# A change to a kernel

A Trainium2 kernel in Tile for eight cores. Each change is traced through the code before it is run; then its result is given, and at the end why.

## The inputs

From the reference program:

~~~python
D_MODEL = 1024
BATCH = 1
SEQ = 1024
DEPTH = 2
N_MIXERS = 2
N_S5_LAYERS = (DEPTH + 1) // 2
N_ATTN_LAYERS = DEPTH // 2
N_META = 16
GRID_W = 64
HEAD_DIM = 64
N_Q_HEADS = D_MODEL // HEAD_DIM
N_KV_HEADS = N_Q_HEADS // 4
Q_PER_KV = N_Q_HEADS // N_KV_HEADS
QKV_WIDTH = (N_Q_HEADS + 2 * N_KV_HEADS) * HEAD_DIM
QUERY_BLOCK = 128
ROPE_THETA = 10000.0
ROPE_AXIS_DIM = HEAD_DIM // 2
QK_EPS = 1e-6
S5_GROUP_CH = 16
S5_GROUPS = D_MODEL // S5_GROUP_CH
S5_STATE = 64
S5_DT_MIN = 1e-3
S5_DT_MAX = 1e-1
D_FF = -(-8 * D_MODEL // (3 * 256)) * 256
LN_EPS = 1e-5
DEEPNORM_ALPHA = (2.0 * DEPTH) ** 0.25
DEEPNORM_BETA = (8.0 * DEPTH) ** -0.25
kernel_name = "hybrid_s5_gqa_deepnorm_encoder"
~~~

The reference program's inputs, by name, type and shape, before any split over the cores:

~~~text
x: bfloat16 [1, 1024, 1024]
meta_tokens: bfloat16 [16, 1024]
s5_lambda_re: bfloat16 [1, 2, 64, 64]
s5_lambda_im: bfloat16 [1, 2, 64, 64]
s5_log_dt: bfloat16 [1, 2, 64]
s5_b_re: bfloat16 [1, 2, 64, 64, 16]
s5_b_im: bfloat16 [1, 2, 64, 64, 16]
s5_c_re: bfloat16 [1, 2, 64, 16, 64]
s5_c_im: bfloat16 [1, 2, 64, 16, 64]
s5_d: bfloat16 [1, 1024]
s5_w_glu: bfloat16 [1, 1024, 1024]
s5_w_out: bfloat16 [1, 1024, 1024]
attn_w_qkv: bfloat16 [1, 1024, 1536]
attn_q_gain: bfloat16 [1, 64]
attn_k_gain: bfloat16 [1, 64]
attn_w_out: bfloat16 [1, 1024, 1024]
ffn_w_gate: bfloat16 [2, 1024, 2816]
ffn_w_up: bfloat16 [2, 1024, 2816]
ffn_w_down: bfloat16 [2, 2816, 1024]
ln_gain: bfloat16 [2, 2, 1024]
ln_bias: bfloat16 [2, 2, 1024]
~~~

## The kernel

This version passes the check below. Parts that the changes do not touch are left out, as marked.

~~~python
import contextlib
import math
import numpy as np
import concourse.bass as bass
import concourse.tile as tile
from concourse import mybir
from concourse.libnrt import PhysicalAddress, get_dma_mask_from_physical, logical_to_physical_core_id
F32 = mybir.dt.float32
I32 = mybir.dt.int32
BF = mybir.dt.bfloat16
FP = mybir.dt.float16
AF = mybir.ActivationFunctionType
ALU = mybir.AluOpType
AX = mybir.AxisListType
ENG = mybir.EngineType
LNEXP = "natural_log_exp_and_others"
ALL8 = ("core_a", "core_b", "hbm")
GROUPS = [list(range(8))]
D = 1024
NT = 130
ALPHA = float((2.0 * 2) ** 0.25)
MAGIC = 12582912.0
TWO_PI = 6.283185
LN_EPS = 1e-5
QK_EPS = 1e-6
NCH = 130
def input_shard_spec():
    return {
        "s5_lambda_re": (None, None, ALL8, None),
        "s5_lambda_im": (None, None, ALL8, None),
        "s5_log_dt": (None, None, ALL8),
        "s5_b_re": (None, None, ALL8, None, None),
        "s5_b_im": (None, None, ALL8, None, None),
        "s5_c_re": (None, None, ALL8, None, None),
        "s5_c_im": (None, None, ALL8, None, None),
        "s5_d": (None, ALL8),
    }
def _rope_table():
    rows = np.repeat(np.arange(16), 64).astype(np.float32)
    cols = np.tile(np.arange(64), 16).astype(np.float32)
    inv = (10000.0 ** (-np.arange(0, 32, 2, dtype=np.float32) / np.float32(32))).astype(np.float32)
    ar, ac = rows[:, None] * inv[None], cols[:, None] * inv[None]
    cos = np.concatenate([np.cos(ar), np.cos(ar), np.cos(ac), np.cos(ac)], 1)
    sin = np.concatenate([-np.sin(ar), np.sin(ar), -np.sin(ac), np.sin(ac)], 1)
    return np.concatenate([cos, sin], 1).astype(np.float32)
def _const_table():
    fwd_b, bwd_b = 7 - np.arange(8), np.arange(8)
    fwd_c, bwd_c = np.arange(9), 8 - np.arange(9)
    kk = np.stack([np.concatenate([fwd_b, fwd_c]), np.concatenate([bwd_b, bwd_c])])
    kk = np.repeat(kk[:, None, :], 4, 1).reshape(-1)
    row = np.concatenate([kk, np.arange(NCH)]).astype(np.float32)
    return np.concatenate([np.eye(128, dtype=np.float32), np.tile(row[None], (128, 1))], 1)
class K:
    pass
def kernel(tc, ins, outs):
    nc = tc.nc
    S = K()
    S.tc, S.nc, S.ins = tc, nc, ins
    consts = nc.inline_tensor(_const_table(), name="consts_tab")
    rope = nc.inline_tensor(_rope_table(), name="rope_tab")
    with (
        tc.sbuf_pool(name="wp", bufs=18) as wp,
        tc.sbuf_pool(name="cp", bufs=1) as cp,
        tc.manual_schedule(engines={ENG.Pool, ENG.Activation, ENG.DVE, ENG.PE, ENG.SP}),
        contextlib.ExitStack() as stack,
    ):
        S.wp, S.cp = wp, cp
        S.npp = 0
        def open_ps():
            S.npp += 1
            S.pst = contextlib.ExitStack()
            S.pp = S.pst.enter_context(tc.psum_pool(name="pp%d" % S.npp, bufs=8))
        def close_ps():
            S.pst.close()
        def ps(shape, dt=F32):
            return S.pp.tile(shape, dt, tag="ps", name="ps")
        def warm(n, p=None):
            p = ps([128, 512]) if p is None else p
            for _ in range(n):
                nc.tensor.matmul(p[:, 0:512], S.ones[:], S.wrm[:], start=True, stop=True, skip_group_check=True)
        S.ps, S.open_ps, S.close_ps, S.warm = ps, open_ps, close_ps, warm
        open_ps()
        stack.callback(close_ps)
        cst = cp.tile([128, 128 + 8 * 17 + NCH], F32, name="cst")
        s5 = K()
        s5.lam = cp.tile([8, 3, 128], BF, name="lam")
        s5.ldt = cp.tile([8, 2], BF, name="ldt")
# ... lines 88 to 94 left out
        xrow = cp.tile([128, D], BF, name="xrow")
        nc.sync.dma_start(out=xrow[:], in_=ins["x"][0, bass.ds(pid * 128, 128), :])
        mrow = cp.tile([2, D], BF, name="mrow")
        nc.sync.dma_start(out=mrow[:], in_=ins["meta_tokens"][bass.ds(pid * 2, 2), :])
        csr = cp.tile([128, 128], F32, name="csr")
        nc.sync.dma_start(out=csr[:], in_=rope[bass.ds(pid * 128, 128), :])
        lnr = cp.tile([64, 128], BF, name="lnr")
        nc.sync.dma_start(out=lnr[0:32, :], in_=ins["ln_gain"][:, :, :].rearrange("i j (n p) -> (i j n) p", p=128))
        nc.sync.dma_start(out=lnr[32:64, :], in_=ins["ln_bias"][:, :, :].rearrange("i j (n p) -> (i j n) p", p=128))
        qkg = cp.tile([128, 2, 64], BF, name="qkg")
        nc.sync.dma_start(out=qkg[:, 0, :], in_=ins["attn_q_gain"][0, :].partition_broadcast(128))
        nc.sync.dma_start(out=qkg[:, 1, :], in_=ins["attn_k_gain"][0, :].partition_broadcast(128))
        S.idf = cst[:, 0:128]
        idb = cp.tile([128, 128], BF, name="idb")
        idh = cp.tile([128, 128], FP, name="idh")
        def make_ident():
            nc.vector.tensor_copy(idb[:], S.idf)
            nc.vector.tensor_copy(idh[:], S.idf)
        S.make_ident = make_ident
        ones = cp.tile([128, 128], BF, name="ones")
        nc.gpsimd.memset(ones[:], 1.0 / D)
        S.wrm = cp.tile([128, 512], BF, name="wrm")
        nc.gpsimd.memset(S.wrm[:].bitcast(I32), 0)
        cb = cp.tile([128, 4], F32, name="cb")
# ... lines 119 to 121 left out
        nc.gpsimd.memset(cb[:, 3:4], LN_EPS / (ALPHA * ALPHA))
        S.cb, S.idb, S.idh, S.ones, S.cst = cb, idb, idh, ones, cst
        W = weight_stream(S)
        w_glu = [W.cols(ins["s5_w_glu"][0], 256 * i, 256) for i in range(4)]
        w_so = [W.cols(ins["s5_w_out"][0], 256 * i, 256) for i in range(4)]
        wg0, wu0 = [], []
        def gate_up0(a, b):
            for i in range(a, b):
                wg0.append(W.cols(ins["ffn_w_gate"][0], 256 * i, 256))
                wu0.append(W.cols(ins["ffn_w_up"][0], 256 * i, 256))
        gate_up0(0, 4)
        gT = s5_mixer(S, s5)
        gate = cp.tile([128, 8], BF, name="gate0")
        nc.sync.dma_start(out=gate[:], in_=gT[:, 0, 0:8])
        gate_up0(4, 11)
        S.lnp = cp.tile([128, 64], F32, name="lnp")
# ... lines 138 to 140 left out
        xT = cp.tile([128, 8, NT], F32, name="xT")
# ... lines 142 to 151 left out
        st3 = cp.tile([128, 2, 6], F32, name="st3")
        gp3 = stack.enter_context(tc.sbuf_pool(name="gp3", bufs=1))
        g3 = gp3.tile([128, 2, D], BF, name="g3")
        x3 = gp3.tile([128, D], FP, name="x3")
        h3f = gp3.tile([128, 8, 128], FP, name="h3f")
        with (
            tc.sbuf_pool(name="fmp", bufs=1) as fm,
            tc.sbuf_pool(name="atp", bufs=1) as ap,
        ):
            S.cp = fm
            def at(shape, dt, name, bufs=1):
                return ap.tile(shape, dt, name=name, tag=name, bufs=bufs)
            att = attn_setup(S, csr, qkg, at)
            S.warm(4)
            z = fm.tile([128, 8, NT], BF, name="z")
            for b in range(3):
# ... lines 168 to 172 left out
                th = fm.tile([128, 3, NT], FP, name="th", bufs=2)
# ... lines 174 to 176 left out
            def evict1(r, p, sl):
                nc.vector.scalar_tensor_tensor(r, p, 0.5, xT[:, sl], ALU.mult, ALU.add)
# ... lines 179 to 182 left out
            nc.scalar.preload_act_table_set(LNEXP)
            for i, (nm, l) in enumerate((("ln_gain", 1), ("ln_bias", 1))):
                nc.sync.dma_start(out=g3[:, i, :], in_=ins[nm][1, l, :].partition_broadcast(128))
            w_kv = [W.part(ins["attn_w_qkv"][0], 512 * i, 4, 1024, 512) for i in range(2)]
            w_q = [[W.part(ins["attn_w_qkv"][0], 512 * i, 4, 512 * j, 512) for i in range(2)] for j in range(2)]
            def evict2(r, p, sl):
                nc.vector.scalar_tensor_tensor(r, h1[:, sl], ALPHA, p, ALU.mult, ALU.add)
            h2 = proj_ln(S, lambda n, k: wd0[k // 2][:, k % 2, n * 128:(n + 1) * 128], hid, 22, evict2, 1)
            wg1, wu1, w_ao = [], [], []
            def later_weights():
                w_ao.extend(W.rows(ins["attn_w_out"][0], 256 * i, 2) for i in range(4))
                for i in range(11):
                    wg1.append(W.cols(ins["ffn_w_gate"][1], 256 * i, 256))
                    wu1.append(W.cols(ins["ffn_w_up"][1], 256 * i, 256))
            attention(S, att, at, x3, h3f, st3, h2, w_kv, w_q, w_ao, later_weights)
            wd1 = [W.rows(ins["ffn_w_down"][1], 256 * i, 2) for i in range(11)]
        with tc.sbuf_pool(name="fin", bufs=1) as fn:
            S.cp = fn
            oall = fn.tile([128, 4, 8, 256], BF, name="oall")
# ... lines 202 to 205 left out
            st4 = fn.tile([128, 2, 6], F32, name="st4")
            r4 = []
            for hf in range(2):
                p = ps([128, 512])
                for n in range(4):
                    nc.tensor.matmul(p[:, n * 128:(n + 1) * 128], h3f[:, hf * 4 + n, :], idh[:], start=(n == 0), stop=False, skip_group_check=True)
                for k in range(22):
                    nc.tensor.matmul(p[:], hid1[:, k, :], wd1[k // 2][:, k % 2, hf * 512:(hf + 1) * 512], start=False, stop=(k == 21), skip_group_check=True)
                nc.vector.bn_stats(st4[:, hf, :], p[:])
                r4.append(p)
            mv, nmr, rs = ln_scale(S, st4, 3)
            xo = fn.tile([128, D], FP, name="xo")
            ob = fn.tile([128, 4, 256], BF, name="ob")
# ... lines 219 to 223 left out
            with tc.collective(replica_groups=GROUPS, shared_outs=[oall[:]], sems=4) as cc:
                for arm in tc.SwitchCoreId([ENG.Pool], n=512):
                    rank = arm.logical % 8
                    to = logical_to_physical_core_id(arm.logical - rank, arm.node_id_4, trn_type="TRN2")
                    pa = PhysicalAddress.from_phys(to, node_id=arm.node_id_4)
                    mask = get_dma_mask_from_physical(arm.pa.phys, to)
                    for q in range(4):
                        cc.remote_dma(oall[:, q, rank], ob[:, q], remote_sem=cc.sems[q], pid=pa.pnc, routing_id=pa.rid, dma_engine_mask=mask)
                    if rank == 0:
                        total = sum(
# ... lines 234 to 240 left out
def weight_stream(S):
    nc, wp = S.nc, S.wp
    class Stream:
        def new(self):
            return wp.tile([128, 2048], BF, tag="w", name="w")
        def cols(self, w, c0, n):
            t = self.new()[:].rearrange("p (k c) -> p k c", k=8)
            nc.sync.dma_start(out=t, in_=w[:, c0:c0 + n].rearrange("(k p) c -> p k c", p=128))
            return t
        def rows(self, w, r0, nk):
            t = self.new()[:].rearrange("p (k c) -> p k c", k=nk)
            nc.sync.dma_start(out=t, in_=w[r0:r0 + 128 * nk, :].rearrange("(k p) c -> p k c", p=128))
            return t
        def part(self, w, r0, nk, c0, n):
            t = self.new()[:].rearrange("p (k c) -> p k c", k=nk)
            nc.sync.dma_start(out=t, in_=w[r0:r0 + 128 * nk, c0:c0 + n].rearrange("(k p) c -> p k c", p=128))
            return t
    return Stream()
def load_s5(S, s, pid):
    nc, ins, cp = S.nc, S.ins, S.cp
    s.xc = cp.tile([128, 8, 128], BF, name="xc")
    nc.sync.dma_start(out=s.xc[:], in_=ins["x"][0, :, bass.ds(pid * 128, 128)].rearrange("(j t) c -> j t c", t=8))
    s.xm = cp.tile([2, 8, 128], BF, name="xm")
    nc.sync.dma_start(out=s.xm[:], in_=ins["meta_tokens"][:, bass.ds(pid * 128, 128)].rearrange("(j t) c -> j t c", t=8))
    s.b = cp.tile([128, 2, 8, 16], BF, name="bload")
    for i, nm in enumerate(("s5_b_re", "s5_b_im")):
        nc.scalar.dma_start(out=s.b[:, i, :, :], in_=ins[nm][0].rearrange("d (gp g2) n c -> (g2 n) (d gp) c", g2=2))
    s.c = cp.tile([128, 2, 2, 2, 64], BF, name="cload")
    for i, nm in enumerate(("s5_c_re", "s5_c_im")):
        for dup in range(2):
            nc.sync.dma_start(out=s.c[:, i, :, dup, :], in_=ins[nm][0].rearrange("d g c n -> (g c) d n"))
    s.d = cp.tile([8, 16], BF, name="dload")
    nc.scalar.dma_start(out=s.d[:], in_=ins["s5_d"][0].rearrange("(g c) -> g c", c=16))
    return s
def s5_mixer(S, s):
    nc, tc, cp, ps = S.nc, S.tc, S.cp, S.ps
    V, A, G, T = nc.vector, nc.scalar, nc.gpsimd, nc.tensor
    gT = cp.tile([128, 8, NT], BF, name="gT")
    gs = cp.tile([128, 8, NT], BF, name="gs")
    with tc.sbuf_pool(name="s5p", bufs=1) as sp:
        def t(shape, dt, name, tag=None, bufs=1):
            return sp.tile(shape, dt, name=name, tag=tag or name, bufs=bufs)
# ... lines 283 to 300 left out
        lr, li, dt = (t([128, 8], F32, n) for n in ("lr", "li", "dt"))
        A.activation(dt[:], p[:, 2, :], AF.Exp)
        V.tensor_copy(lr[:], p[:, 0, :])
        V.tensor_copy(li[:], p[:, 1, :])
# ... lines 305 to 309 left out
        def bc(a, n):
            return a.unsqueeze(2).to_broadcast([128, 8, n])
        ke = t([128, 8, 17], F32, "ke")
        tt(ke[:], bc(ea[:], 17), kk, ALU.mult)
        mag = t([128, 8, 17], F32, "mag")
        m8 = t([128, 8], F32, "m8")
        A.activation(m8[:], ea[:], AF.Exp, scale=8.0)
        A.activation(mag[:], ke[:], AF.Exp)
        A.preload_act_table_set("trig_and_small")
        ts(r1[:], f1[:], MAGIC, MAGIC, ALU.add, ALU.subtract)
        tt(f1[:], f1[:], r1[:], ALU.subtract)
        def frac_steps(base, mult, shape, name):
            ang, rr = (t(shape, F32, name + x) for x in "ab")
            yield ang, rr
            eng = G if name == "jt" else V
            eng.tensor_tensor(ang[:], base, mult, ALU.mult)
            ts(rr[:], ang[:], MAGIC, MAGIC, ALU.add, ALU.subtract)
            yield
            eng.tensor_tensor(ang[:], ang[:], rr[:], ALU.subtract)
            ts(rr[:].bitcast(I32), ang[:].bitcast(I32), 0x7FFFFFFF, None, ALU.bitwise_and)
            yield
        fs = frac_steps(bc(f1[:], 17), kk, [128, 8, 17], "pt")
        pf, pa = next(fs)
        next(fs)
        next(fs)
        psn, pcs = t([128, 8, 17], F32, "psn"), t([128, 8, 17], F32, "pcs")
        A.activation(psn[:], pf[:], AF.Sin, scale=TWO_PI)
        A.activation(pcs[:], pa[:], AF.Sin, scale=-TWO_PI, bias=S.cb[:, 0:1])
        f8, r8 = t([128, 8], F32, "f8"), t([128, 8], F32, "r8")
        ts(f8[:], f1[:], 8.0, None, ALU.mult)
# ... lines 340 to 349 left out
        xmg = t([2, 8, 16, 8], BF, "xmg")
        A.copy(xmg[:], s.xm[:].rearrange("j s (g c) -> j g c s", c=16))
        bx = t([128, 2, 8, 16, 8], BF, "bx")
        for i in range(2):
# ... lines 354 to 390 left out
        dcol = t([128, 8], F32, "dcol")
        A.copy(dcol[:], p[:])
        dd = t([128, 8, 128], BF, "dd")
        for q in range(2):
            p = ps([128, 4, NCH], BF)
            for i in range(4):
                g = q * 4 + i
                T.transpose(p[:, i, 0:2], xmg[:, g].rearrange("j c s -> j (c s)"), S.idb[0:2, 0:2])
                T.transpose(p[:, i, 2:NCH], xg[:, g].rearrange("j c s -> j (c s)"), S.idb[:])
            A.copy(u[:, q * 4:q * 4 + 4, :], p[:])
        csb = t([128, 2, 8, 16], BF, "csb")
        for i in range(2):
# ... lines 403 to 409 left out
        for i, src in enumerate((prb, pib)):
            A.copy(prx[:, i], src[:].rearrange("p q k -> p (q k)").unsqueeze(2).to_broadcast([128, 72, 16]))
        m8t = t([128, 8, NCH], F32, "m8t")
        A.copy(m8t[:, :, 1:NCH], bc(m8[:], NCH - 1))
        def bq(a, n):
            return a.unsqueeze(2).to_broadcast([128, 8, 16, n])
        bw = t([128, 2, 8, 16, 8], BF, "bw")
        xs = [t([128, 8, 16, 8], BF, "bwx%d" % i, "bwx%d" % (i % 2)) for i in range(4)]
        ys = [t([128, 8, 9, 16], BF, "cwx%d" % i) for i in range(4)]
        def cmul(eng, o, i, j):
            eng.tensor_tensor(ys[o][:], prx[:, i].rearrange("p (q k) c -> p q k c", k=9), csb[:, j].unsqueeze(2).to_broadcast([128, 8, 9, 16]), ALU.mult)
        wt = t([128, 2, 8, 128], BF, "wt")
        wps = []
        def wtr(c):
            p = ps([128, 8, 128], BF)
            for q in range(8):
                T.transpose(p[:, q, :], bw[:, c, q].rearrange("p a b -> p (a b)"), S.idb[:])
            wps.append(p)
# ... lines 428 to 437 left out
        A.activation(tsn[:], jf[:], AF.Sin, scale=TWO_PI)
        A.copy(wt[:, 0], wps[0][:])
        A.activation(tcs[:], ja[:], AF.Sin, scale=-TWO_PI, bias=S.cb[:, 0:1])
        G.memset(m8t[:, :, 0:1], 0.0)
# ... lines 442 to 455 left out
        for d in range(2):
            vs = []
            for c in range(2):
                v = t([128, 4, NCH], BF, "v", "v", 4)
                for gq in range(2):
                    p = ps([128, 2, NCH])
                    for i in range(2):
                        gp = gq * 2 + i
                        for g2 in range(2):
                            g = gp * 2 + g2
                            rhs = u[:, g, :] if d == 0 else u[:, g, ::-1]
                            T.matmul(p[g2 * 64:g2 * 64 + 64, i, :], wt[:, c, d * 4 + gp, g2 * 64:g2 * 64 + 64], rhs, start=True, stop=True, skip_group_check=True)
                    A.copy(v[:, gq * 2:gq * 2 + 2, :], p[:])
                vs.append(v)
            vall.append(vs)
# ... lines 471 to 476 left out
        for d in range(2):
            vs = vall[d]
            sl = slice(d * 4, d * 4 + 4)
            for c in range(2):
# ... lines 481 to 487 left out
                tt(w[:, c, sl], x[:], y[:], ALU.subtract if c else ALU.add)
                if d == 0 and c == 0:
                    for g2 in range(2):
                        hs = slice(g2 * 64, g2 * 64 + 64)
                        tt(cw[hs, 1, :, :, g2, :], ys[2][hs], ys[3][hs], ALU.subtract)
                V.tensor_tensor_scan(ws[:, c, sl].rearrange("p q j -> p (q j)"), m8t[:, sl].rearrange("p q j -> p (q j)"), w[:, c, sl].rearrange("p q j -> p (q j)"), 0.0, ALU.mult, ALU.add)
            for i, (c, tab) in enumerate(((0, tcs), (1, tns), (1, tcs), (0, tsn))):
                o = pst[i]
                dst = o[:, 0:4, 2:132] if d == 0 else o[:, 4:8, 130:0:-1]
                (G if i == 3 or (d == 0 and i == 2) else V).tensor_tensor(dst, ws[:, c, sl], tab[:, sl], ALU.mult)
        for g in range(8):
            A.activation(dd[:, g], S.idb[:], AF.Copy, scale=dcol[:, g:g + 1])
        pq = [ps([128, 4, 8, 16]) for _ in range(2)]
        for c in range(2):
            for gp in range(4):
                for sidx in range(8):
                    for d in range(2):
                        for g2 in range(2):
# ... lines 506 to 510 left out
                            else:
                                rhs, o = cw[hs, c, q, 8 - sidx:9, g2, :], pq[g2][:, gp, 0:sidx + 1, :]
                            T.matmul(o, lhsT, rhs, start=(gp == 0 and sidx == 0 and c == 0 and d == 0), stop=False, skip_group_check=True)
        for gp in range(4):
            for g2 in range(2):
                T.matmul(pq[g2][:, gp].rearrange("p t c -> p c t"), S.idb[:], dd[:, gp * 2 + g2], start=False, stop=(gp == 3), skip_group_check=True)
        for g2 in range(2):
            A.copy(tp[:, :, g2, :, g2, :], pq[g2][:])
        gtok = gs[:, :, 0:128].rearrange("p s (j t) -> p t s j", t=8)
        gmet = gs[:, :, 128:NT].rearrange("p (j h) m -> p h j m", j=2)
        py = [ps([128, 2, NCH]) for _ in range(4)]
        yg = [t([128, 2, NCH], BF, "yg%d" % gp) for gp in range(4)]
        def yscan(gp, d):
            for k4 in range(4):
                for tg in range(2):
                    q = d * 4 + gp
                    k0 = tg * 4 + 1 - d
                    lhsT = cw[:, k4 // 2, q, k0:k0 + 4].rearrange("p k g c -> p (k g c)")
                    rhs = pst[k4][:, q, 1:131] if d == 0 else pst[k4][:, q, 2:132]
                    T.matmul(py[gp][:, tg, :], lhsT, rhs, start=(d == 0 and k4 == 0 and tg == 0), stop=(d == 1 and k4 == 3), skip_group_check=True)
        for gp in range(4):
            yscan(gp, 0)
        for gp in range(4):
            for g2 in range(2):
                for tg in range(2):
                    T.matmul(py[gp][:, tg, :], tp[:, gp, g2, tg * 4:tg * 4 + 4].rearrange("p k g c -> p (k g c)"), u[:, gp * 2 + g2, :], start=False, stop=False, skip_group_check=True)
        for gp in range(4):
            yscan(gp, 1)
            A.activation(yg[gp][:], py[gp][:], AF.Gelu)
            hs = slice(gp * 32, gp * 32 + 32)
            for i in range(4):
                src = yg[gp][i * 32:i * 32 + 32]
                (V.tensor_copy if i < 3 else A.copy)(gtok[hs, i::4], src[:, :, 2:NCH].rearrange("p a (s j) -> p a s j", s=8))
                G.tensor_copy(gmet[hs, i // 2::2, :, i % 2], src[:, :, 0:2])
        with tc.collective(replica_groups=GROUPS, shared_outs=[gT[:]], sems=1) as cc:
            (ra,) = cc.sems
            i1 = cc.remote_dma_broadcast_einops(gT[:], gs[:], remote_sem=ra, rearrange="R p S f -> S p R f")
            cc.wait_inc(ra, i1, acquire=[gT[:]])
    return gT
def proj_ln(S, wsel, src, nk, evict, idx):
    nc, cp, ps = S.nc, S.cp, S.ps
    V, A, T = nc.vector, nc.scalar, nc.tensor
    r = cp.tile([128, 8, NT], FP, name="rr", tag="rr", bufs=1)
    rq = cp.tile([128, 8, NT], BF, name="rq", tag="rq", bufs=1)
    st = ps([128, 2, NT])
    pieces = ((0, 3), (3, 6), (6, 7), (7, 8))
    def stats(a, b):
        for n in range(a, b):
            T.matmul(st[:, 0], S.ones[:], r[:, n], start=(n == 0), stop=(n == 7), skip_group_check=True)
            T.matmul(st[:, 1], S.ones[:], rq[:, n], start=False, stop=(n == 7), skip_group_check=True)
    for j, (a, b) in enumerate(pieces):
        p = ps([128, 3, NT])
# ... lines 563 to 569 left out
    stats(*pieces[-1])
    S.warm(9)
    msq = cp.tile([128, NT], F32, name="msq", tag="msq", bufs=1)
    var = cp.tile([128, NT], F32, name="var", tag="var", bufs=1)
    rs = cp.tile([128, NT], FP, name="rsd", tag="rsd", bufs=1)
    x = cp.tile([128, 8, NT], FP, name="xn", tag="xn", bufs=1)
    h = cp.tile([128, 8, NT], FP, name="hf", tag="hf", bufs=2)
    mean = cp.tile([128, NT], FP, name="mean", tag="mean", bufs=1)
    A.activation(msq[:], st[:, 0], AF.Square)
    A.copy(mean[:], st[:, 0])
    V.tensor_tensor(var[:], st[:, 1], msq[:], ALU.subtract)
    A.activation(var[:], var[:], AF.Ln, bias=S.cb[:, 1:2])
    A.activation(rs[:], var[:], AF.Exp, scale=-0.5)
    for c in range(2):
        V.tensor_tensor(x[:, c * 4:c * 4 + 4], r[:, c * 4:c * 4 + 4], mean[:].unsqueeze(1).to_broadcast([128, 4, NT]), ALU.subtract)
    for c in range(2):
        V.tensor_tensor(x[:, c * 4:c * 4 + 4], x[:, c * 4:c * 4 + 4], rs[:].unsqueeze(1).to_broadcast([128, 4, NT]), ALU.mult)
        for k in range(c * 4, c * 4 + 4):
            g, bb = S.lnp[:, idx * 8 + k:idx * 8 + k + 1], S.lnp[:, 32 + idx * 8 + k:33 + idx * 8 + k]
            if k in (3, 6, 7):
                A.activation(h[:, k], x[:, k], AF.Identity, scale=g, bias=bb)
            else:
                V.tensor_scalar(h[:, k], x[:, k], g, bb, ALU.mult, ALU.add)
    return h
def ln_scale(S, st, eps):
    nc, cp = S.nc, S.cp
    V, A = nc.vector, nc.scalar
    mv = cp.tile([128, 2], F32, name="bmv", tag="bmv", bufs=2)
    V.bn_aggr(mv[:], st[:].rearrange("p a b -> p (a b)"))
    rs = cp.tile([128, 1], F32, name="brs", tag="brs", bufs=2)
    A.activation(rs[:], mv[:, 1:2], AF.Ln, bias=S.cb[:, eps:eps + 1])
    A.activation(rs[:], rs[:], AF.Exp, scale=-0.5)
    nmr = cp.tile([128, 1], F32, name="bnm", tag="bnm", bufs=2)
    V.scalar_tensor_tensor(nmr[:], mv[:, 0:1], -1.0, rs[:], ALU.mult, ALU.mult)
    return mv, nmr, rs
def ffn_up(S, hf, wg, wu, n, sc=None):
    nc, cp, ps = S.nc, S.cp, S.ps
    per = 512 // n
    hid = cp.tile([128, 22, n], BF, name="hid", tag="hid", bufs=1)
    for f0 in range(0, 22, per):
        fs = list(range(f0, min(22, f0 + per)))
        pg, pu = ps([128, per, n]), ps([128, per, n])
        for p, w in ((pg, wg), (pu, wu)):
            for i, f in enumerate(fs):
                for k in range(8):
                    nc.tensor.matmul(p[:, i, :], w[f // 2][:, k, (f % 2) * 128:(f % 2) * 128 + 128], hf[:, k, :], start=(k == 0), stop=(k == 7))
        sg = cp.tile([128, per, n], FP, name="sg", tag="sg", bufs=2)
        nc.scalar.activation(sg[:, 0:len(fs)], pg[:, 0:len(fs)], AF.Silu)
        o, i0, i1 = hid[:, f0:f0 + len(fs)], pu[:, 0:len(fs)], sg[:, 0:len(fs)]
        if sc is None:
            nc.vector.tensor_tensor(o, i0, i1, ALU.mult)
        else:
            nc.vector.scalar_tensor_tensor(o, i0, sc, i1, ALU.mult, ALU.mult)
    return hid
def rms_rope(S, t, p, np_, nh, ct, st, out, tag):
    nc = S.nc
    V, A = nc.vector, nc.scalar
    pv = p.rearrange("p (h d) -> p h d", d=64)
    sq = t([128, nh, 64], FP, "sq" + tag)
    ss = t([128, nh], F32, "ss" + tag)
    xn = t([128, nh, 64], FP, "xn" + tag)
    a = t([128, nh, 64], FP, "ra" + tag)
    b = t([128, nh, 64], FP, "rb" + tag)
    def s1():
        A.activation(sq[0:np_], pv, AF.Square, scale=0.125)
    def s2():
        V.tensor_reduce(ss[0:np_], sq[0:np_], AX.X, ALU.add)
    def s3():
        A.activation(ss[0:np_], ss[0:np_], AF.Ln, bias=S.cb[0:np_, 2:3])
        A.activation(ss[0:np_], ss[0:np_], AF.Exp, scale=-0.5)
    def s4():
        s4a()
        s4b(V)
    def s4a():
        V.tensor_tensor(xn[0:np_], pv, ss[0:np_].unsqueeze(2).to_broadcast([np_, nh, 64]), ALU.mult)
    def s4b(e):
        if st is None:
            e.tensor_tensor(out, xn[0:np_], ct, ALU.mult)
            return
        e.tensor_tensor(a[:], xn[:], ct, ALU.mult)
        xv = xn[:].rearrange("p h (a b c) -> p (h a) b c", a=2, b=2)
        e.tensor_tensor(b[:].rearrange("p h (a b c) -> p (h a) b c", a=2, b=2), xv[:, :, ::-1, :], st.rearrange("p h (a b c) -> p (h a) b c", a=2, b=2), ALU.mult)
        e.tensor_tensor(out, a[:], b[:], ALU.add)
    return s1, s2, s3, s4, s4a, s4b
def attn_setup(S, csr, qkg, t):
    nc = S.nc
    V, G = nc.vector, nc.gpsimd
    a = K()
    base = t([128, 2, 2, 64], F32, "ropeb")
    for i, sc in ((0, 0.125), (1, 1.0)):
        g = qkg[:, i, :]
        V.scalar_tensor_tensor(base[:, i, 0, :], csr[:, 0:64], sc, g, ALU.mult, ALU.mult)
        gv = g.rearrange("p (a b c) -> p a b c", a=2, b=2)
        sv = csr[:, 64:128].rearrange("p (a b c) -> p a b c", a=2, b=2)
        ov = base[:, i, 1, :].rearrange("p (a b c) -> p a b c", a=2, b=2)
        for b in range(2):
            V.scalar_tensor_tensor(ov[:, :, b], sv[:, :, b], sc, gv[:, :, 1 - b], ALU.mult, ALU.mult)
    a.ctq, a.stq = t([128, 16, 64], FP, "ctq"), t([128, 16, 64], FP, "stq")
    a.ctk, a.stk = t([128, 4, 64], FP, "ctk"), t([128, 4, 64], FP, "stk")
    for o, i, j, nh in ((a.ctk, 1, 0, 4), (a.stk, 1, 1, 4), (a.ctq, 0, 0, 16), (a.stq, 0, 1, 16)):
        G.tensor_copy(o[:], base[:, i, j, :].unsqueeze(1).to_broadcast([128, nh, 64]))
    a.kg4 = t([2, 4, 64], FP, "kg4")
    G.tensor_copy(a.kg4[:], qkg[0:2, 1, :].unsqueeze(1).to_broadcast([2, 4, 64]))
    a.mall = t([64, 8, 16], FP, "mall")
    a.kall = t([128, 8, 512], FP, "kall")
    a.vall = t([128, 8, 260], FP, "vall")
    a.kmt = t([128, 4, 128], FP, "kmt")
    a.vloc = t([128, 4, 65], FP, "vloc")
    a.vmt = t([128, 4, 65], FP, "vmt")
    a.qt = t([128, 16, 128], FP, "qt")
    G.memset(a.kall[64:128], 0.0)
    G.memset(a.kall[64:65], 1.0)
    G.memset(a.kmt[:], 0.0)
    G.memset(a.kmt[64:65, :, 0:16], 1.0)
    G.memset(a.vmt[:], 0.0)
    G.memset(a.vloc[:, :, 64:65], 1.0)
    G.memset(a.vmt[0:16, :, 64:65], 1.0)
    G.memset(a.qt[64:128], 0.0)
    return a
def attention(S, a, t, x3, h3f, st3, h2, w_kv, w_q, w_ao, later_weights):
    nc, tc, ps = S.nc, S.tc, S.ps
    V, A, G, T = nc.vector, nc.scalar, nc.gpsimd, nc.tensor
    kall, vall, kmt, vmt, qt = a.kall, a.vall, a.kmt, a.vmt, a.qt
    S.close_ps()
    stack = contextlib.ExitStack()
    pa = stack.enter_context(tc.psum_pool(name="pa", bufs=2))
    pk = pa.tile([128, 512], F32, tag="p1", name="pk")
    pqt = [pa.tile([128, 2, 512], F32, tag="p2", name="pq") for _ in range(2)]
    pqs = [pqt[j][:, 0] for j in range(2)]
    pmt = pa.tile([2, 512], F32, tag="ms", name="pm")
    pm = pmt[:]
    def qmm(j):
        for k in range(8):
            T.matmul(pqs[j], h2[:, k, 0:128], w_q[j][k // 4][:, k % 4, :], start=(k == 0), stop=(k == 7))
    kr = t([128, 4, 64], FP, "kr")
    qr = t([128, 16, 64], FP, "qr")
    kmr = t([2, 4, 64], FP, "kmr")
    rk = rms_rope(S, t, pk[:, 0:256], 128, 4, a.ctk[:], a.stk[:], kr[:], "k")
    rq = [rms_rope(S, t, pqs[j], 128, 8, a.ctq[:, j * 8:j * 8 + 8], a.stq[:, j * 8:j * 8 + 8], qr[:, j * 8:j * 8 + 8], "q%d" % j) for j in range(2)]
    rm = rms_rope(S, t, pm[:, 0:256], 2, 4, a.kg4[:], None, kmr[:], "m")
    kloc = t([64, 512], FP, "kloc")
    for k in range(8):
        T.matmul(pk[:], h2[:, k, 0:128], w_kv[k // 4][:, k % 4, :], start=(k == 0), stop=(k == 7))
    vmr = t([2, 4, 64], FP, "vmr")
    mloc = t([64, 16], FP, "mloc")
    mall = a.mall
    def qtr(j, p):
        for h in range(8):
            T.transpose(p[:, h, :], qr[:, j * 8 + h, :], S.idh[:])
        A.copy(qt[0:64, j * 8:j * 8 + 4], p[:, 0:4])
        A.copy(qt[0:64, j * 8 + 4:j * 8 + 8], p[:, 4:8])
    qmm(0)
    rk[0]()
    rk[1]()
    rk[2]()
    rk[3]()
    A.copy(a.vloc[:, :, 0:64], pk[:, 256:512].rearrange("p (h d) -> p h d", d=64))
    rq[0][0]()
    p = pa.tile([64, 4, 128], FP, tag="p1", name="pkt")
    for h in range(4):
        T.transpose(p[:, h, :], kr[:, h, :], S.idh[:])
    A.copy(kloc[:], p[:].rearrange("p h t -> p (h t)"))
    for k in range(8):
        T.matmul(pm, h2[:, k, 128:NT], w_kv[k // 4][:, k % 4, :], start=(k == 0), stop=(k == 7))
    rq[0][1]()
    rq[0][2]()
    rm[0]()
    A.copy(vmr[:].rearrange("p h d -> p (h d)"), pm[:, 256:512])
    qmm(1)
    rq[0][3]()
    rm[1]()
    rm[2]()
    rq[1][0]()
    qtr(0, pa.tile([64, 8, 128], FP, tag="ms", name="pq0t"))
    rm[3]()
    rq[1][1]()
    rq[1][2]()
    p = pa.tile([64, 2, 4, 2], FP, tag="ms", name="pmt")
    for h in range(4):
        T.transpose(p[:, 0, h, :], kmr[:, h, :], S.idh[0:2, 0:2])
        T.transpose(p[:, 1, h, :], vmr[:, h, :], S.idh[0:2, 0:2])
    A.copy(mloc[:], p[:].rearrange("p a h j -> p (a h j)"))
    rq[1][4]()
    with tc.collective(replica_groups=GROUPS, shared_outs=[kall[0:64], mall[:], vall[:]], sems=3) as cc:
        ra, rb, rc = cc.sems
        i1 = cc.remote_dma_broadcast_einops(kall[0:64], kloc[:], remote_sem=ra, repeat="R p f -> S p R f")
        i3 = cc.remote_dma_broadcast_einops(vall[:], a.vloc[:].rearrange("p h d -> p (h d)"), remote_sem=rc, repeat="R p f -> S p R f")
        i2 = cc.remote_dma_broadcast_einops(mall[:], mloc[:], remote_sem=rb, repeat="R p f -> S p R f")
        cc.wait_inc(ra, i1, acquire=[kall[0:64]])
        cc.wait_inc(rb, i2, acquire=[mall[:]])
        cc.wait_inc(rc, i3, acquire=[vall[:]])
    gate = t([128, 8], FP, "gate")
    nc.sync.dma_start(out=gate[0:64], in_=mall[:, 0, 0:8])
    later_weights()
    mx = t([128, 16, 3], F32, "mx")
    osb = t([128, 16, 64], FP, "osb")
    nm = t([128, 16], FP, "nm")
    ot = t([128, 8, 128], FP, "ot")
    with stack:
        pts, avs = {}, {}
        def p1(h):
            for hf in range(2):
                p = pa.tile([128, 4, 128], F32, tag="p1", name="p1")
                T.matmul(p[:], qt[:, h, :], kall[:, hf * 4:hf * 4 + 4, (h // 4) * 128:(h // 4) * 128 + 128], start=True, stop=True)
                V.tensor_reduce(mx[:, h, hf:hf + 1], p[:].rearrange("p a b -> p (a b)"), AX.X, ALU.max)
        def negmax(g):
            pn = pa.tile([128, 512], F32, tag="ms", name="pnm")
            pm4 = pn[:, 0:64].rearrange("p (a b) -> p a b", a=4)
            for i in range(4):
                T.matmul(pm4[:, i, :], qt[:, g * 4 + i, :], kmt[:, g, 0:16], start=(i == 0), stop=(i == 3), skip_group_check=True)
            V.tensor_reduce(mx[:, g * 4:g * 4 + 4, 2], pm4, AX.X, ALU.max)
            V.tensor_reduce(nm[:, g * 4:g * 4 + 4], mx[:, g * 4:g * 4 + 4], AX.X, ALU.max, negate=True)
            for i in range(4):
                T.matmul(pn[64:65, i * 128:(i + 1) * 128], nm[:, g * 4 + i:g * 4 + i + 1], S.idh[:], start=(i == 0), stop=(i == 3), skip_group_check=True)
            A.copy(qt[64:65, g * 4:g * 4 + 4].rearrange("p a q -> p (a q)"), pn[64:65, :])
        def p2(g, i):
            rhs = qt[:, g * 4:g * 4 + 4].rearrange("p a q -> p (a q)")
            if i == 0:
                pts[g] = t([128, 9, 512], FP, "pt", bufs=2)
            pt = pts[g]
            p = pa.tile([128, 2, 512], F32, tag="p2", name="p2")
            if i < 4:
                for j in range(2):
                    T.matmul(p[:, j], kall[:, 2 * i + j, g * 128:(g + 1) * 128], rhs, start=True, stop=True)
                A.activation(pt[:, 2 * i:2 * i + 2], p[:], AF.Exp)
            else:
                T.matmul(p[:, 0], kmt[:, g, :], rhs, start=True, stop=True)
                A.activation(pt[:, 8], p[:, 0], AF.Exp)
        def av(g, i):
            if i == 0:
                avs[g] = pa.tile([128, 4, 65], F32, tag="ms", name="pav")
            p, pt = avs[g], pts[g]
            for r in range(9):
                v = vall[:, r, g * 65:(g + 1) * 65] if r < 8 else vmt[:, g, :]
                T.matmul(p[:, i, :], pt[:, r, i * 128:(i + 1) * 128], v, start=(r == 0), stop=(r == 8))
        def norm(g):
            p = avs[g]
            rc = t([128, 4], F32, "rc", bufs=2)
            V.reciprocal(rc[:], p[:, :, 64])
            V.scalar_tensor_tensor(osb[:, g * 4:g * 4 + 4], p[:, :, 0:64], 1.0 / ALPHA, rc[:].unsqueeze(2).to_broadcast([128, 4, 64]), ALU.mult, ALU.mult)
        def otr(g):
            p = pa.tile([128, 2, 128], FP, tag="ms", name="pot")
            for j in range(2):
                i = g * 2 + j
                T.transpose(p[:, j, :], osb[:, 2 * i:2 * i + 2].rearrange("p a d -> p (a d)"), S.idh[:])
            V.tensor_copy(ot[:, 2 * g:2 * g + 2], p[:])
        pw = pa.tile([128, 2, 512], F32, tag="p2", name="pw")
        S.warm(4, pw[:, 0])
        p1(0)
        S.warm(2, pw[:, 0])
        p1(1)
        S.warm(2, pw[:, 0])
        rq[1][5](G)
        vmT = t([64, 4, 8, 2], FP, "vmT")
        mv = mall[:].rearrange("p r (x h j) -> p x h r j", x=2, h=4)
        G.tensor_copy(kmt[0:64, :, 0:16].rearrange("p h (r j) -> p h r j", j=2), mv[:, 0])
        G.tensor_copy(vmT[:], mv[:, 1])
        p1(2)
        S.warm(2, pw[:, 0])
        p1(3)
        S.warm(4, pw[:, 0])
        negmax(0)
        S.warm(2, pw[:, 0])
        po = []
        def outp(hf, ks):
            for k in ks:
                T.matmul(po[hf][:], ot[:, k, :], w_ao[k // 2][:, k % 2, hf * 512:(hf + 1) * 512], start=False, stop=(k == 7), skip_group_check=True)
        def resid(hf):
            po.append(pa.tile([128, 512], F32, tag="p1", name="po"))
            for n in range(4):
                T.matmul(po[hf][:, n * 128:(n + 1) * 128], h2[:, hf * 4 + n, 0:128], S.idh[:], start=(n == 0), stop=False, skip_group_check=True)
        lead = {(0, 0): (4, 5), (0, 1): (6, 7)}
        for g in range(4):
            for i in range(4):
                p2(g, i)
                for h in lead.get((g, i), (g * 4 + i + 6,)):
                    if h < 16:
                        p1(h)
                if (g, i) == (0, 0):
                    qtr(1, pa.tile([64, 8, 128], FP, tag="ms", name="pq1t"))
                    p = pa.tile([16, 4, 64], FP, tag="ms", name="pvm")
                    for h in range(4):
                        T.transpose(p[:, h, :], vmT[:, h].rearrange("p r j -> p (r j)"), S.idh[0:64, 0:64])
                    A.copy(vmt[0:16, :, 0:64], p[:])
                if g > 0:
                    av(g - 1, i)
                if i == 2 and g < 3:
                    negmax(g + 1)
                if g == 3:
                    if i % 2 == 0:
                        resid(i // 2)
                    outp(i // 2, (0, 1) if i % 2 == 0 else (2, 3))
            p2(g, 4)
            if g > 0:
                norm(g - 1)
                otr(g - 1)
        outp(0, (4, 5))
        outp(1, (4, 5))
        for i in range(4):
            av(3, i)
        norm(3)
        otr(3)
        for hf in range(2):
            outp(hf, (6, 7))
            V.bn_stats(st3[:, hf, :], po[hf][:])
        pw = pa.tile([128, 2, 512], F32, tag="p2", name="pw")
        S.warm(9, pw[:, 0])
        mv, nmr, rs = ln_scale(S, st3, 3)
        V.tensor_scalar(x3[:, 0:512], po[0][:], mv[:, 0:1], rs[:], ALU.subtract, ALU.mult)
        A.activation(x3[:, 512:D], po[1][:], AF.Identity, scale=rs[:], bias=nmr[:])
        for ks in (range(5), range(5, 8)):
            p = pa.tile([128, 5, 128], FP, tag="ms", name="pxt")
            for k in ks:
                T.transpose(p[:, k % 5, :], x3[:, k * 128:(k + 1) * 128], S.idh[:])
            for k in ks:
                g, bb = S.lnp[:, 16 + k:17 + k], S.lnp[:, 48 + k:49 + k]
                if k < 5:
                    V.tensor_scalar(h3f[:, k], p[:, k % 5], g, bb, ALU.mult, ALU.add)
                else:
                    A.activation(h3f[:, k], p[:, k % 5], AF.Identity, scale=g, bias=bb)
            S.warm(3, pw[:, 0])
    S.open_ps()
~~~

## The check

Each version is built for the chip and then run in the instruction-level simulator with its race detector on. The run must end, and the outputs must be finite and agree with the reference within bounds. A version can fail by a data race, a semaphore race, a deadlock, NaN or inf, wrong values, a read of memory that it has not written, or a refusal by the build. The simulator fills memory that was never written with NaN and refuses most reads of bytes that still belong to an earlier tile. Tile gives a tile its slot at its first write; tiles of one tag take their slots in the order in which the code first writes them, while other ready work may be reordered; a deadlock over slots is found when the kernel is built.

## Change 1, to the kernel above

~~~diff
--- before.py
+++ after.py
@@ -772,16 +772,25 @@
                 p = pa.tile([128, 4, 128], F32, tag="p1", name="p1")
                 T.matmul(p[:], qt[:, h, :], kall[:, hf * 4:hf * 4 + 4, (h // 4) * 128:(h // 4) * 128 + 128], start=True, stop=True)
                 V.tensor_reduce(mx[:, h, hf:hf + 1], p[:].rearrange("p a b -> p (a b)"), AX.X, ALU.max)
-        def negmax(g):
+        def negmax_a(h0, n):
             pn = pa.tile([128, 512], F32, tag="ms", name="pnm")
-            pm4 = pn[:, 0:64].rearrange("p (a b) -> p a b", a=4)
-            for i in range(4):
-                T.matmul(pm4[:, i, :], qt[:, g * 4 + i, :], kmt[:, g, 0:16], start=(i == 0), stop=(i == 3), skip_group_check=True)
-            V.tensor_reduce(mx[:, g * 4:g * 4 + 4, 2], pm4, AX.X, ALU.max)
-            V.tensor_reduce(nm[:, g * 4:g * 4 + 4], mx[:, g * 4:g * 4 + 4], AX.X, ALU.max, negate=True)
-            for i in range(4):
-                T.matmul(pn[64:65, i * 128:(i + 1) * 128], nm[:, g * 4 + i:g * 4 + i + 1], S.idh[:], start=(i == 0), stop=(i == 3), skip_group_check=True)
-            A.copy(qt[64:65, g * 4:g * 4 + 4].rearrange("p a q -> p (a q)"), pn[64:65, :])
+            pm4 = pn[:, 0:n * 16].rearrange("p (a b) -> p a b", a=n)
+            for i in range(n):
+                T.matmul(pm4[:, i, :], qt[:, h0 + i, :], kmt[:, h0 // 4, 0:16], start=(i == 0), stop=(i == n - 1), skip_group_check=True)
+            V.tensor_reduce(mx[:, h0:h0 + n, 2], pm4, AX.X, ALU.max)
+            V.tensor_reduce(nm[:, h0:h0 + n], mx[:, h0:h0 + n], AX.X, ALU.max, negate=True)
+            return pn
+        def negmax_b(h0, n, pn):
+            for i in range(n):
+                T.matmul(pn[64:65, i * 128:(i + 1) * 128], nm[:, h0 + i:h0 + i + 1], S.idh[:], start=(i == 0), stop=(i == n - 1), skip_group_check=True)
+            A.copy(qt[64:65, h0:h0 + n].rearrange("p a q -> p (a q)"), pn[64:65, 0:n * 128])
+        def p2h(j, i):
+            if j == 0 and i == 0:
+                pts[0] = t([128, 9, 512], FP, "pt", bufs=2)
+            p = pa.tile([128, 4, 256], F32, tag="p2", name="p2h")
+            for r in range(4):
+                T.matmul(p[:, r], kall[:, 4 * i + r, 0:128], qt[:, 2 * j:2 * j + 2].rearrange("p a q -> p (a q)"), start=(r % 2 == 0), stop=(r % 2 == 1), skip_group_check=True)
+            A.activation(pts[0][:, 4 * i:4 * i + 4, j * 256:(j + 1) * 256], p[:], AF.Exp)
         def p2(g, i):
             rhs = qt[:, g * 4:g * 4 + 4].rearrange("p a q -> p (a q)")
             if i == 0:
@@ -807,8 +816,8 @@
             rc = t([128, 4], F32, "rc", bufs=2)
             V.reciprocal(rc[:], p[:, :, 64])
             V.scalar_tensor_tensor(osb[:, g * 4:g * 4 + 4], p[:, :, 0:64], 1.0 / ALPHA, rc[:].unsqueeze(2).to_broadcast([128, 4, 64]), ALU.mult, ALU.mult)
-        def otr(g):
-            p = pa.tile([128, 2, 128], FP, tag="ms", name="pot")
+        def otr(g, tag="ms"):
+            p = pa.tile([128, 2, 128], FP, tag=tag, name="pot")
             for j in range(2):
                 i = g * 2 + j
                 T.transpose(p[:, j, :], osb[:, 2 * i:2 * i + 2].rearrange("p a d -> p (a d)"), S.idh[:])
@@ -824,12 +833,13 @@
         mv = mall[:].rearrange("p r (x h j) -> p x h r j", x=2, h=4)
         G.tensor_copy(kmt[0:64, :, 0:16].rearrange("p h (r j) -> p h r j", j=2), mv[:, 0])
         G.tensor_copy(vmT[:], mv[:, 1])
+        S.warm(2, pw[:, 0])
+        pn = negmax_a(0, 2)
         p1(2)
         S.warm(2, pw[:, 0])
+        negmax_b(0, 2, pn)
         p1(3)
-        S.warm(4, pw[:, 0])
-        negmax(0)
-        S.warm(2, pw[:, 0])
+        qtr(1, pa.tile([64, 8, 128], FP, tag="ms", name="pq1t"))
         po = []
         def outp(hf, ks):
             for k in ks:
@@ -838,31 +848,43 @@
             po.append(pa.tile([128, 512], F32, tag="p1", name="po"))
             for n in range(4):
                 T.matmul(po[hf][:, n * 128:(n + 1) * 128], h2[:, hf * 4 + n, 0:128], S.idh[:], start=(n == 0), stop=False, skip_group_check=True)
-        lead = {(0, 0): (4, 5), (0, 1): (6, 7)}
-        for g in range(4):
+        p2h(0, 0)
+        pn = negmax_a(2, 2)
+        p1(4)
+        p2h(0, 1)
+        negmax_b(2, 2, pn)
+        p1(5)
+        p2h(1, 0)
+        p = pa.tile([16, 4, 64], FP, tag="ms", name="pvm")
+        for h in range(4):
+            T.transpose(p[:, h, :], vmT[:, h].rearrange("p r j -> p (r j)"), S.idh[0:64, 0:64])
+        A.copy(vmt[0:16, :, 0:64], p[:])
+        p1(6)
+        p2h(1, 1)
+        p1(7)
+        p2(0, 4)
+        pn = negmax_a(4, 4)
+        p1(8)
+        negmax_b(4, 4, pn)
+        for g in range(1, 4):
             for i in range(4):
                 p2(g, i)
-                for h in lead.get((g, i), (g * 4 + i + 6,)):
-                    if h < 16:
-                        p1(h)
-                if (g, i) == (0, 0):
-                    qtr(1, pa.tile([64, 8, 128], FP, tag="ms", name="pq1t"))
-                    p = pa.tile([16, 4, 64], FP, tag="ms", name="pvm")
-                    for h in range(4):
-                        T.transpose(p[:, h, :], vmT[:, h].rearrange("p r j -> p (r j)"), S.idh[0:64, 0:64])
-                    A.copy(vmt[0:16, :, 0:64], p[:])
-                if g > 0:
-                    av(g - 1, i)
                 if i == 2 and g < 3:
-                    negmax(g + 1)
+                    pn = negmax_a(g * 4 + 4, 4)
+                if i == 3 and g < 3:
+                    negmax_b(g * 4 + 4, 4, pn)
+                if g * 4 + i + 5 < 16:
+                    p1(g * 4 + i + 5)
+                if i == 0 and g > 1:
+                    otr(g - 2, "p1")
+                av(g - 1, i)
                 if g == 3:
                     if i % 2 == 0:
                         resid(i // 2)
                     outp(i // 2, (0, 1) if i % 2 == 0 else (2, 3))
             p2(g, 4)
-            if g > 0:
-                norm(g - 1)
-                otr(g - 1)
+            norm(g - 1)
+        otr(2)
         outp(0, (4, 5))
         outp(1, (4, 5))
         for i in range(4):
~~~

### Trace

1. Hunks in diff order.
   - `negmax(g)` becomes `negmax_a(h0, n)` and `negmax_b(h0, n, pn)`. It touches tag `ms`, `mx`, `nm`, row 64 of `qt`, and the shape `pn[:, 0:n*16]`.
   - `p2h(j, i)` is new: tag `p2`, `[128, 4, 256]` F32, and `pts[0]`.
   - `otr` takes a `tag`.
   - The lead-in after `G.tensor_copy(vmT[:], mv[:, 1])` is reordered: warms move, `negmax_a(0, 2)` / `negmax_b(0, 2, pn)` go around `p1(2)`, and `qtr(1, ...)` moves up.
   - Group 0 is written out by hand.
   - The loop runs `range(1, 4)` with `p1(g * 4 + i + 5)`, `negmax_a` at i=2 and `negmax_b` at i=3. `otr(g - 2, "p1")` runs at i=0 for g>1, and `otr(2)` follows the loop.

2. Split helpers, n=2. `pm4` is `pn[:, 0:32]` as `[128, 2, 16]`. The output `mx[:, 0:2, 2]` is `[128, 2]`, and the input is reduced over X, so the shapes agree. In `negmax_b` the matmuls fill `pn[64:65, 0:256]`, and the copy reads `pn[64:65, 0:n * 128]`, the same 256 columns. The first `start` clears the bank's bits after `pm4` has been consumed, and Tile orders that overwrite behind the reduce. For n=4 the numbers equal the old code's.

3. `p2h` banks. `[128, 4, 256]` F32 is 4096 bytes, two banks. Is r=1 with `start=False` safe in the bank r=0 opened? The Trainium skill's PSUM page states that a first matmul clears the written bits over the whole 2 KiB bank of the quadrants it writes, and that a later matmul overwrites where the bit is clear. So r=0 writes columns 0-255 and r=1 overwrites columns 256-511. r=2 and r=3 repeat this in the second bank. Each output stays inside one bank. The Exp reads `[128, 4, 256]` and writes `pts[0][:, 4*i:4*i+4, j*256:(j+1)*256]`, the same shape.

4. Coverage of `pts[0]`. The calls (0,0), (0,1), (1,0), (1,1) fill rows 0-7 for columns 0-255 and 256-511, and `p2(0, 4)` fills row 8. `p2h(0, *)` needs row 64 of heads 0-1, written by `negmax_b(0, 2, pn)`. `p2h(1, *)` and `p2(0, 4)` need heads 2-3, written by `negmax_b(2, 2, pn)`, which precedes them. Every byte is written before `av(0, 0)`.

5. Tag `p2` slots. `pqt[0]` and `pqt[1]` come first, then `pw`, `p2h(0,0)`, `p2h(0,1)` and so on. The last use of this `pw` is the warm after `p1(2)`, ahead of `p2h(0, 0)` on the PE queue. `p2h(0,0)` takes the slot of `pqt[1]`, whose last reader is `rq[1][4]()`. `p2h(0,1)` takes that of `pw`. No wait points forward.

6. Tag `ms` slots, order of first writes: pn(0), pq1t, pn(2), pvm, pn(4), avs[0], pn(8), avs[1], pn(12), avs[2], pot(2), avs[3]. Each needs one of the two slots free. pn(2) can take pn(0)'s, ended by `negmax_b(0, 2, pn)`. pvm can take pq1t's, ended by the copies in `qtr`. avs[1] at (2,0) can take pn(8)'s, ended by `negmax_b` at (1,3). avs[2] at (3,0) can take pn(12)'s, ended by `negmax_b` at (2,3). pot(2) can take avs[1]'s, ended by `norm(1)`. avs[3] can take avs[2]'s, ended by `norm(2)`. There is no cycle.

7. Tag `p1` and `otr`. `otr(0, "p1")` runs at (2,0) after `norm(0)`, and `otr(1, "p1")` at (3,0) after `norm(1)`. The tile is 512 bytes, one bank. `resid(0)` follows at (3,0) and `resid(1)` at (3,2), with no `p1(h)` left by then. `outp(0, (0, 1))` reads `ot` 0-1 from `otr(0)`. `outp(0, (2, 3))` reads `ot` 2-3 from `otr(1)`. `outp(0, (4, 5))` comes after `otr(2)`. Readers follow writers.

8. Who writes `mx` before each `negmax_a`? `p1(h)` writes `mx[:, h, 0:1]` and `mx[:, h, 1:2]`. `negmax_a` itself writes only index 2, then reads `mx[:, h0:h0 + n]` whole.
   - `negmax_a(0, 2)`: `p1(0)` and `p1(1)` are earlier.
   - `negmax_a(2, 2)`: `p1(2)` and `p1(3)` are earlier.
   - `negmax_a(4, 4)`: `p1(4)` to `p1(7)` are earlier; `p1(8)` follows it.

9. The loop at g=1. At i=0, `g * 4 + i + 5` is 9, so `p1(9)` runs. At i=1 it is 10. At i=2 the code runs `p2(1, 2)`, then `pn = negmax_a(g * 4 + 4, 4)`, which is `negmax_a(8, 4)`, and only then `p1(11)`. Is head 11 written anywhere earlier? The earlier calls are 0-8 outside the loop and 9, 10 inside it; no other printed line writes `mx`. So `V.tensor_reduce(nm[:, 8:12], mx[:, 8:12], ...)` reads `mx[:, 11, 0:2]` before its first write.

10. Could reordering rescue it? The kernel runs under `tc.manual_schedule` with DVE in its engine list, so the Vector queue keeps the written order. Tile's dependency tracking also takes program order: `p1(11)`'s reduce becomes a write after this read, and so is held behind it. The old code called `p1(11)` at (1,1) and `negmax(2)` at (1,2), after `p1(12)`. The new index is one step behind, and `negmax_a` moved ahead of the `p1` in its own trip.

11. What lies in those bytes? `mx = t([128, 16, 3], F32, "mx")` has one slot in `atp`, tagged on its own, and no memset touches it. The pool opens after `s5p` was closed, so the bytes either were never written or hold an earlier pool's tile. The exact address cannot be formed from the printed lines. In the second case the read is refused.

12. The next trip repeats it. At (2,2), `negmax_a(12, 4)` comes before `p1(15)` (8 + 2 + 5). That is a second instance, met later.

13. Remaining places. `qtr(1, ...)` writes heads 8-15 of `qt` before `p1(8)`, and `rq[1][5](G)` filled `qr` before it. Row 64 for heads 8-11 is set at (1,3), after `p1(11)`, so no score maximum sees a shifted row. `pts[2]` at (2,0) takes the slot of `pts[0]`, last read by `av(0, 3)` at (1,3). `vmt` is filled before `av(0, 0)`.

14. Weighing. The banks, slots and group 0 close. One fault stands, certain on every schedule: `negmax_a(8, 4)` reads two columns of `mx` for head 11 that nothing has written. The forecast is a read of unwritten or stale memory. NaN on the way is the nearest other description, should the bytes be fresh and the flag come only from the arithmetic.

Verdict before the run: it reads memory that it has not written, or goes out of bounds (chance of passing: 3 in 100).

### Result

The version read memory that it had not written, or went out of bounds.

~~~text
concourse.bass_interp.WorkerFailure: Worker process crashed during simulation: 1 (exit code 1), 2 (exit code 1), 3 (exit code 1), 4 (exit code 1), 5 (exit code 1), 6 (exit code 1), 7 (exit code 1), 8 (exit code 1)
Worker 1 raised RuntimeError: Attempt to read data for sbuf tensor mx_2063 (id: 252) accessed memory that's potentially conflicting with
- cwx1_351 (line 282, id: 96)
(The other workers' errors are in this exception's `raised`, and on stderr.)
~~~

## Trying a fix

Steps 9 to 11 found it: `mx_2063` (id 252) is read for head 11 in bytes of `cwx1_351` (id 96), the `ys[1]` tile of `s5p`. `p1(g * 4 + i + 5)` must precede `negmax_a`; moving it also mends head 15 of step 12.

~~~diff
--- before.py
+++ after.py
@@ -870,10 +870,10 @@
             for i in range(4):
                 p2(g, i)
+                if g * 4 + i + 5 < 16:
+                    p1(g * 4 + i + 5)
                 if i == 2 and g < 3:
                     pn = negmax_a(g * 4 + 4, 4)
                 if i == 3 and g < 3:
                     negmax_b(g * 4 + 4, 4, pn)
-                if g * 4 + i + 5 < 16:
-                    p1(g * 4 + i + 5)
                 if i == 0 and g > 1:
                     otr(g - 2, "p1")
~~~

`p1(11)` at (1,2) and `p1(15)` at (2,2) now come before `negmax_a(8, 4)` and `negmax_a(12, 4)`, so all columns of `mx` are written when read. `p1(12)` now precedes `negmax_b(8, 4, pn)`, but that call writes row 64 of heads 8 to 11 only. The order within each PSUM tag is unchanged. A second fault hidden in the `p2h` accumulation flags remains the small risk. Chance of passing: 90 in 100.

The patched version passed the check.

The run confirms that producing heads 11 and 15 before `negmax_a` ends the refused read and that values and slots hold; the patched version was not run on a chip. The patch cures the fault. At g=2 `p1(15)` no longer stands between `negmax_a(12, 4)` and `negmax_b(12, 4, pn)`, and no other `p1` replaces it. No run tested the `p2h` or `otr` hunks alone.

## Why change 1 failed

The rule comes from the code: `negmax_a` reduces `mx[:, h0:h0 + n]` whole, so `p1` must have run for all `n` heads, four in the loop. Before the change `g * 4 + i + 6` protected this, with `p1(11)` at (1,1) and `p1(15)` at (2,1), ahead of `negmax` at i=2.

A chip could give wrong outputs (not run): leftover S5 bytes would enter the maximum. A finite shift cancels in the softmax, but an arbitrary one can underflow or overflow `AF.Exp` or the FP16 `nm`.

The trace in hindsight. The forecast rests on the right cause, and steps 9, 10 and 12 decided it; their indices recount correctly. Step 11 left two cases open, fresh bytes or an earlier pool's tile, and the message settles the second. The instance of step 12 is real in the failing version and absent from the patched version. The orders of first writes in steps 5 and 6 recount correctly, and the pass agrees that there is no cycle. The left-out lines did not matter to the verdict.

To carry over. When a software-pipelined loop is reindexed and a consumer is moved ahead of the producer in its own trip, list the producer's index at every trip and check that every index the consumer reads was produced before it, ahead of the loop, in an earlier trip or earlier in its own.
